# A change to a kernel

A Trainium2 kernel in raw Bass. Each change is traced through the code before it is run; then its result is given, and at the end why.

## The inputs

From the reference program:

~~~python
D_MODEL = 1024
BATCH = 1
SEQ = 512
DEPTH = 2
D_MIX = D_MODEL
D_CONV = D_MIX // 4
D_LRU = D_MIX // 4
D_ATTN = D_MIX // 2
CONV_KERNEL = 31
LRU_HEADS = 4
LRU_HEAD_DIM = D_LRU // LRU_HEADS
LRU_CONV = 4
LRU_C = 8.0
HEAD_DIM = 64
N_Q_HEADS = D_ATTN // HEAD_DIM
N_KV_HEADS = 2
GQA_REP = N_Q_HEADS // N_KV_HEADS
KV_DIM = N_KV_HEADS * HEAD_DIM
WINDOW = 128
BLOCK = 128
REL_BUCKETS = 32
REL_MAX_DIST = 128
D_FF = 2816
ALPHA = (2.0 * DEPTH) ** 0.25
BETA = (8.0 * DEPTH) ** -0.25
LN_EPS = 1e-5
D_IN = 2 * D_CONV + 2 * D_LRU + D_ATTN + 2 * KV_DIM
DEPTH_2 = 1
CTX_LEN = 256
GRID_W = 64
CHUNK = 128
ROWS_PER_CHUNK = CHUNK // GRID_W
EPS = 1e-6
SSD_HEAD_DIM = 64
SSD_HEADS = D_MODEL // SSD_HEAD_DIM
SSD_WIDTH = SSD_HEADS * SSD_HEAD_DIM
SSD_GROUPS = 4
SSD_STATE = 128
SSD_CONV = 3
DT_MIN = 0.001
DT_MAX = 0.1
GN = SSD_GROUPS * SSD_STATE
N_XBC = SSD_WIDTH + 2 * GN
N_SCAN = N_XBC + 2 * SSD_HEADS
MLP_WIDTH = D_MODEL
MLP_GROUP_DIM = 128
N_EXPERTS = 16
def setup_inputs(seed=0):
    out = dict(first_inputs(seed))
    for name, value in second_inputs(seed + 1).items():
        if name != "x":
            out[name + "_2"] = value
    return out
def setup_inputs(seed=0):
    import zlib
    import numpy as np
    out = dict(_drawn_inputs(seed))
    spreads = {}
    factors = {'lru_bx': 8.0, 'attn_sinks': 6.59, 'c_ctx_2': 2.76, 'd_skip_2': 8.0}
    for name, (base, spread) in spreads.items():
        noise = np.random.default_rng([zlib.crc32(name.encode()), seed]).standard_normal(out[name].shape)
        drawn = base * np.exp(spread * noise) if base else spread * noise
        out[name] = __import__('jax').numpy.asarray(drawn.astype(out[name].dtype))
    for name, factor in factors.items():
        out[name] = (out[name] * factor).astype(out[name].dtype)
    return out
~~~

## The kernel

This version passes the check below. Parts that the changes do not touch are left out, as marked.

~~~python
import concourse.bass as bass
from concourse import mybir
from contextlib import ExitStack
import numpy as np
def first_block_program(nc, d, mem):
    f32 = mybir.dt.float32
    ALU, ACT, AX = mybir.AluOpType, mybir.ActivationFunctionType, mybir.AxisListType
    ALPHA = (2.0 * 2) ** 0.25
    L, KT, FT, T = 2, 8, 22, 512
    HEADS, WIN = 8, 128
    SLOTS, HT, HK = 4, T // 2, FT // 2
    ctx = ExitStack()
    with ctx:
        arena, psum, scratch = mem["arena"], mem["psum"], mem["scratch"]
# ... lines 15 to 27 left out
        xT = place(KT, T)
# ... lines 29 to 59 left out
        hid = place(7, HK, HT)
        blocks = [place(5, HT) for _ in range(2)]
# ... lines 62 to 84 left out
        x_sum = r_flat.rearrange("p (c k h t) -> p c k h t", c=2, k=4, h=2)
# ... lines 86 to 88 left out
        def bank(b):
            return psum[:, b, :]
# ... lines 91 to 105 left out
        hid_block = HK * HT
        free_at = hid_at + 5 * hid_block
        finer = [words(at, 4, 2, 128) for at in (hid_at, hid_at + 1024, free_at, free_at + 1024)]
# ... lines 109 to 111 left out
        w_extra = words(x_at, 4, 3, 256)
# ... lines 113 to 116 left out
        s1, s2 = s12[:, 0, :, :], s12[:, 1, :, :]
# ... lines 118 to 128 left out
        def p5_of(i):
            return p5_odd if i % 2 else p5_even
# ... lines 131 to 143 left out
        unit_done, x_ready, silu_done = sem("unit_done"), sem("x_ready"), sem("silu_done")
        sums_ready, xs_ready, hid_ready, first_ready, r_ready = map(sem, (
            "sums_ready", "xs_ready", "hid_ready", "first_ready", "r_ready"))
        cur_ready = sem("cur_ready")
        finer_ready, prod_done, snap_done, mult_done = map(sem, ("finer_ready", "prod_done", "snap_done", "mult_done"))
# ... lines 149 to 162 left out
        UP, OUT = HK, 14
        PARTS = ((0, 3), (3, 3), (6, 3), (9, 2))
        DOWN = 4 * len(PARTS)
        FFN_U, MIX_U = 2 * UP + DOWN, OUT + KT
        LAYER_U = 2 * FFN_U + MIX_U
        def ffn_at(f):
            return f // 2 * LAYER_U + f % 2 * (FFN_U + MIX_U)
        def mix_at(l):
            return l * LAYER_U + FFN_U
        def loads_of(g):
            return 3 if g % LAYER_U in range(FFN_U + OUT, FFN_U + MIX_U) else 2
# ... lines 174 to 186 left out
        def _(sp):
# ... lines 188 to 246 left out
            for l in range(L):
# ... lines 248 to 251 left out
                for a, name in enumerate(("lru_wa", "lru_wx")):
# ... lines 253 to 256 left out
                for n, (kind, t) in enumerate(MIX):
# ... lines 258 to 285 left out
        def _(pool):
# ... lines 287 to 326 left out
            def sum_tiles(l, n):
                for i in range(3):
# ... lines 329 to 335 left out
                    else:
                        for k in (2 * i, 2 * i + 1):
                            pool.drain()
                            last = pool.tensor_tensor(acc, acc, rT[:, k, :], ALU.add)
                last.then_inc(acc_ready, 1)
# ... lines 341 to 358 left out
        def _(pe):
# ... lines 360 to 362 left out
            for j, k in enumerate(NORM_ORDER):
# ... lines 364 to 387 left out
            def norm_stats(n):
# ... lines 389 to 394 left out
                for k in range(6):
                    if k % 2 == 0:
                        pe.wait_ge(sq_ready, n * 5 + k // 2 + 1)
                    small(2, xT[:, k, :], k == 0, False)
# ... lines 399 to 404 left out
                for k in (6, 7):
                    pe.wait_ge(sq_ready, n * 5 + k - 2)
                    mm = small(2, xT[:, k, :], False, k == 7)
# ... lines 408 to 428 left out
                pe.wait_ge(ada_rows_in, 64 * 24)
                for h in range(2):
                    for g in range(4):
                        mm = pe.matmul(psum[:, set_at(3, 0) + 1, 48 * h:48 * h + 48],
                                       ada_rows[0:48, g, h * 128:h * 128 + 128], ident[0:48, 0:48],
                                       start=(g == 0), stop=(g == 3))
                mm.then_inc(ada_tr, 1)
            RAW = (B11, B21, B22)
            def products(b0, wv, sv, k, right, first, last, sums_of=None, only=None):
                left = ((0, 0, wv[:, 0, k, 0, :], B11), (0, HT, wv[:, 1, k, 0, :], B21),
                        (3, 0, sv[:, 2, k, :], B22), (1, 0, sv[:, 1, k, :], T2),
                        (1, HT, wv[:, 1, k, 1, :], T4), (2, 0, sv[:, 0, k, :], T1),
                        (2, HT, wv[:, 0, k, 1, :], T3))
                for i, (b, c, w, x) in enumerate(left):
                    if only is not None and (x in RAW) != only:
                        continue
                    if i == 3 and sums_of is not None:
                        pe.wait_ge(xs_ready, sums_of)
                    mm = pe.matmul(psum[:, b0 + b, c:c + HT], w, right(x), start=(first and c == 0),
                                   stop=last, skip_group_check=True)
                return mm
            def fine_product(b0, w, extra, x, fine, first):
                w = w.rearrange("p f (d k c) -> p f d k c", d=2, c=128)
                extra = extra.rearrange("p s (k c) -> p s k c", c=128)
                for n in range(7):
                    for k in range(2):
                        left, right = ((w[:, 0, 1, k, :], x(2 + k, 0)), (extra[:, 1, k, :], fine[:, 2, k, :]),
                                       (w[:, 1, 1, k, :], fine[:, 3, k, :]), (extra[:, 0, k, :], fine[:, 0, k, :]),
                                       (w[:, 0, 0, k, :], x(k, 0)), (w[:, 1, 0, k, :], fine[:, 1, k, :]),
                                       (extra[:, 2, k, :], x(2 + k, 1)))[n]
                        mm = pe.matmul(psum[:, b0 + n // 4, n % 4 * 128:n % 4 * 128 + 128], left, right,
                                       start=(first and k == 0 and n % 4 == 0), stop=False, skip_group_check=True)
                return mm
            def plain_product(b, w, x, first):
                w = w.rearrange("p f (k c) -> p f k c", c=128)
                for f2 in range(2):
                    for k in range(4):
                        mm = pe.matmul(psum[:, b, f2 * HT:f2 * HT + HT], w[:, f2, k, :], x(k),
                                       start=(first and f2 == 0 and k == 0), stop=False, skip_group_check=True)
                return mm
            def fine_unit(f, i):
                at, j, m = ffn_at(f), f * 10 + i - 1, (i + 1) % 2
                b0 = set_at(f, m)
# ... lines 472 to 492 stand in the diff
                wv, sv = w_blocks(slot, 4), w_sums(m, 4)
                for k in range(4):
                    if k_waits:
                        pe.wait_ge(x_ready, (0, 16, 24, 40)[f] + 2 * k + 2)
                    right = {B11: xT[:, k, 0:HT], B21: xT[:, k + 4, 0:HT], B22: xT[:, k + 4, HT:],
                             T1: x_sum[:, 0, k, 0, :], T3: x_sum[:, 0, k, 1, :],
                             T2: x_sum[:, 1, k, 0, :], T4: x_sum[:, 1, k, 1, :]}
                    mm = products(b0, wv, sv, k, right.get, k == 0, k == 3, f * 4 + k + 1 if k_waits else None)
                mm.then_inc(unit_done, 1)
            def ffn(f):
                at = ffn_at(f)
                for m in range(2):
                    pe.wait_ge(sums_ready, f * FFN_U + m + 1)
                    pe.wait_ge(set_free[m], f * 8 + 1)
                    up_unit(f, m, (at + m) % SLOTS, m == 0)
                for i in range(1, UP):
                    fine_unit(f, i)
                for u in range(DOWN):
                    g = at + 2 * UP + u
                    q, (k0, n) = u // 4, PARTS[u % 4]
                    pe.wait_ge(sums_ready, f * FFN_U + 2 * UP + u + 1)
                    if u % 4 == 0:
                        pe.wait_ge(set_free[q % 2], f * 8 + 7 + q // 2)
                        if q:
                            pe.wait_ge(ada_out, 6 * f + 2 * q)
                    if u == 13:
                        norm_centre(f // 2 * 3 + f % 2 * 2)
                    wv, sv = w_blocks(g % SLOTS, n), w_sums(u % 2, n)
                    if q == 0:
                        pe.wait_ge(mult_done, f * HK + k0 + n)
                    for only in ((True, False) if q == 0 else (None,)):
                        if only is False:
                            pe.wait_ge(hid_ready, f * 4 + u + 1)
                        for k in range(n):
                            mm = products(set_at(f, q % 2), wv, sv, k, lambda b: hid[:, b, k0 + k, :],
                                          k0 + k == 0, k0 + k == HK - 1, None, only)
                    mm.then_inc(unit_done, 1)
                    if u in (1, 2, 4, 6, 8, 10):
                        ada_chunk(f, (u if u > 1 else 0) // 2)
                    if u == 14 and f == 3:
                        ada_columns()
                norm_stats(f // 2 * 3 + f % 2 * 2)
            def scores(l, n):
# ... lines 536 to 581 left out
            def mixer(l):
                def unit(n, j0=0, j1=KT):
# ... lines 584 to 592 left out
                    for t in range(4 if kind == "v" else 1):
                        for j in range(j0, j1):
# ... lines 595 to 597 left out
                            if kind == "v":
                                mm = pe.matmul(bank(side)[:, t * 128:(t + 1) * 128],
                                               xT[:, k, t * 128:(t + 1) * 128], w[:, k, :],
                                               start=(j == 0), stop=(j == KT - 1))
                            else:
                                mm = pe.matmul(bank(mix_bank(n)), w[:, k, :], xT[:, k, :],
# ... lines 604 to 678 left out
        def _(act):
# ... lines 680 to 700 left out
            for j, k in enumerate(NORM_ORDER):
                act.wait_ge(x_tr, j + 1)
                act.copy(xT[:, k, :], bank(6 + j % 2)).then_inc(x_ready, 1)
            act.wait_ge(par2_ok, 1)
            act.activation(silu_c[:, :, 0:2].rearrange("p k w -> p w k"),
                           params2[:, 0:16].rearrange("p (w k) -> p w k", w=2), ACT.Silu).then_inc(silu_ok, 1)
            act.wait_ge(y_in, 1)
            act.activation(lam_y, lam_y, ACT.Exp).then_inc(y_exp, 1)
            act.wait_ge(e_ok, 1)
            act.dma_start(scratch, erow[0:HEADS, :].unsqueeze(1).to_broadcast([HEADS, 128, 3 * WIN]))\
               .then_inc(e_out, 16)
            act.wait_ge(consts, 1)
            def early_squares(n):
                for p in range(3):
                    act.wait_ge(diff_ready, n * 4 + p + 1)
                    act.activation(xT[:, 2 * p:2 * p + 2, :], rT[:, 2 * p:2 * p + 2, :], ACT.Square)\
                       .then_inc(sq_ready, 1)
            def norm(n, g):
                act.wait_ge(diff_ready, n * 4 + 4)
                for k in (6, 7):
                    act.activation(xT[:, k, :], rT[:, k, :], ACT.Square).then_inc(sq_ready, 1)
                act.wait_ge(delta_done, n * 2 + 2)
                act.wait_ge(ada_rows_in, 64 * (6, 6, 12, 18, 18, 24)[n])
                act.activation(dsq, psum[:, NORM_AT[n] + 3, 0:128], ACT.Square).then_inc(delta_sq, 1)
                act.wait_ge(small_var, n + 1)
                act.activation(vstd, vstd, ACT.Sqrt, bias=eps_ln).then_inc(std_ready, 1)
                for j, k in enumerate(NORM_ORDER):
                    act.wait_ge(norm_ready, n * KT + j + 1)
                    act.activation(xT[:, k, :], rT[:, k, :], ACT.Identity, bias=col(LNB + g + k),
                                   scale=col(LNG + g + k)).then_inc(x_ready, 1)
            def ffn(f):
                at = ffn_at(f)
                def first_product(to, g, b0):
                    act.wait_ge(unit_done, g + 1)
                    act.copy(to, psum[:, b0, 0:HT]).then_inc(first_ready, 1)
                def snapshot(to, b0):
                    act.copy(snaps[:, to, :], psum[:, b0:b0 + 2, :].rearrange("p b c -> p (b c)")[:, 0:896])\
                       .then_inc(snap_done, 1)
                def silu(i):
                    if i:
                        act.wait_ge(set_free[(i + 1) % 2], f * 8 + 3 + (i - 1) // 2)
                    else:
                        act.wait_ge(set_free[0], f * 8 + 2)
                    gate, _ = gate_up(i)
                    both = snaps[:, gate:gate + 2, 0:T]
                    act.activation(both, both, ACT.Silu).then_inc(silu_done, 1)
                for m in range(2):
                    first_product(snaps[:, 2 * m, T:T + HT], at + m, set_at(f, m))
# ... lines 749 to 758 stand in the diff
                    act.wait_ge(prod_done, 4 * j + 4)
                    act.wait_ge(mult_done, f * UP + i)
                    snapshot(up + 1, b0)
                    act.wait_ge(unit_done, at + 2 * i + 2)
                    snapshot(up, b0)
                silu(UP - 1)
                n = f // 2 * 3 + f % 2 * 2
                act.activation(junk, eps_ln, ACT.Sqrt)
                for q in range(4):
                    if q == 3:
                        early_squares(n)
                    else:
                        for j in (2 * q, 2 * q + 1):
                            a, b = 6 * f + j, set_at(f, (q + 1) % 2) + j % 2
                            act.wait_ge(ada_mm, a + 1)
                            if a:
                                act.wait_ge(ada_rows_in, 64 * a)
                            act.copy(ada_part, psum[:, b, 0:256]).then_inc(ada_out, 1)
                    first_product(blocks[q % 2][:, 4, :], at + 2 * UP + 4 * q + 3, set_at(f, q % 2))
                norm(n, f % 2 * 16)
            def exps(l, n):
                act.wait_ge(max_ready, l * 4 + n + 1)
                first = 0 if n else WIN
                for h in range(HEADS):
                    p = prob[n][:, h, first:]
                    act.activation(p, p, ACT.Exp, bias=nmx[:, n % 2, h:h + 1],
                                   accum_out=esum[:, n % 2, h:h + 1])
                act.activation(esink[:, n % 2, :], esink[:, n % 2, :], ACT.Exp).then_inc(exp_ready, 1)
            def copies(l, n):
                for r in range(4):
                    act.wait_ge(tr_done, l * 16 + n * 4 + r + 1)
                    first = 0 if n else 1
                    src = psum[:, 2 + r % 2, :].rearrange("p (h f q) -> p h f q", f=2, q=128)
                    act.copy(probT[:, 2 * r:2 * r + 2, first:, :], src[:, :, first:, :])\
                       .then_inc(pt_ready, 1)
            def output(l, n):
                act.wait_ge(o_done, l * 4 + n + 1)
                act.copy(yT[:, 4:8, n * 128:(n + 1) * 128],
                         psum[:, 1, :].rearrange("p (j q) -> p j q", q=128)).then_inc(o_used, 1)
            def mixer(l):
                def put(n):
                    kind, t = MIX[n]
# ... lines 801 to 819 left out
                for t in range(2):
                    last = act.activation(i_gate[:, t, :], bank(6 + t), ACT.Sigmoid, bias=col(BX + t))
                last.then_inc(gates_ready, 1)
                put(9)
                act.drain()
                for t in range(2):
                    act.activation(decay[:, t, :], r_gate[:, t, :], ACT.Exp, scale=col(C8 + t))
                    last = act.activation(mult[:, t, :], r_gate[:, t, :], ACT.Tanh, scale=col(NC8 + t))
                last.then_inc(decay_ready, 1)
# ... lines 829 to 864 left out
        def _(dve):
            def x_sums(k, ready):
                dve.wait_ge(x_ready, ready)
                lo, hi = xT[:, k, :].rearrange("p (h t) -> p h t", h=2), xT[:, k + 4, :]
                dve.tensor_tensor(x_sum[:, 0, k, :, :], xT[:, k:k + 5:4, HT:], lo, ALU.subtract)
                dve.drain()
                dve.tensor_tensor(x_sum[:, 1, k, 0, :], hi[:, HT:], x_sum[:, 0, k, 0, :], ALU.subtract)
                dve.drain()
                dve.tensor_tensor(x_sum[:, 1, k, 1, :], hi[:, 0:HT], x_sum[:, 1, k, 0, :], ALU.subtract)\
                   .then_inc(xs_ready, 1)
            def early_diffs(n):
# ... lines 876 to 878 left out
                for p in range(3):
                    two = rT[:, 2 * p:2 * p + 2, :]
                    dve.tensor_tensor(two, two, centre, ALU.subtract).then_inc(diff_ready, 1)
                if n % 3 == 1:
                    dve.tensor_tensor(rT[:, 6, :], rT[:, 6, :], bank(NORM_AT[n]), ALU.subtract)
                    dve.tensor_tensor(xT[:, 7, :], xT[:, 7, :], bank(NORM_AT[n]), ALU.subtract)
                else:
                    dve.tensor_tensor(xT[:, 6:8, :], xT[:, 6:8, :], centre, ALU.subtract)
                dve.drain()
            def norm(n, f):
                of_delta = bank(NORM_AT[n] + 1).unsqueeze(1).to_broadcast([128, 2, T])
                def minus_delta(k):
                    two = rT[:, k:k + 5:4, :]
                    dve.tensor_tensor(two, two, of_delta, ALU.subtract)
# ... lines 893 to 900 left out
                dve.tensor_tensor(vstd, psum[:, NORM_AT[n] + 2, 0:128], dsq, ALU.subtract).then_inc(small_var, 1)
# ... lines 902 to 928 left out
            def sums(side, slot, n, loaded, done):
                dve.wait_ge(w_ready[slot], loaded)
                if done is not None:
                    dve.wait_ge(unit_done, done)
                wv, sv = w_blocks(slot, n), w_sums(side, n)
                a11, a12, a21, a22 = wv[:, 0, :, 0, :], wv[:, 1, :, 0, :], wv[:, 0, :, 1, :], wv[:, 1, :, 1, :]
                dve.tensor_tensor(sv[:, 0, :, :], a21, a22, ALU.add)
                dve.tensor_tensor(a21, a11, a21, ALU.subtract)
                dve.drain()
                dve.tensor_tensor(sv[:, 1, :, :], sv[:, 0, :, :], a11, ALU.subtract)
                dve.drain()
                dve.tensor_tensor(sv[:, 2, :, :], a12, sv[:, 1, :, :], ALU.subtract).then_inc(sums_ready, 1)
            def first_sums(f, u):
                g = ffn_at(f) + u
                sums(u, g % SLOTS, 4, landed(g), g - 1 if f == 2 else None)
            def collect(m, ready, b0):
                ps = psum[:, b0:b0 + 4, :].rearrange("p b (h t) -> p (b h) t", h=2)
                out = blocks[m]
                dve.wait_ge(first_ready, ready)
                dve.tensor_tensor(out[:, 0:5:4, :], out[:, 4:5, :].to_broadcast([128, 2, HT]), ps[:, 1:3, :],
                                  ALU.add)
                dve.drain()
                dve.tensor_tensor(out[:, 1:4:2, :], out[:, 4:5, :].to_broadcast([128, 2, HT]), ps[:, 4:6, :],
                                  ALU.add)
                dve.drain()
                dve.tensor_tensor(out[:, 1, :], out[:, 1, :], ps[:, 6, :], ALU.add)
                dve.tensor_tensor(out[:, 2:4, :], out[:, 3:4, :].to_broadcast([128, 2, HT]), ps[:, 3:5, :],
                                  ALU.add).then_inc(set_free[m], 1)
            def collect_first(f, m):
                b0 = set_at(f, m)
                ps = psum[:, b0:b0 + 4, :].rearrange("p b (h t) -> p (b h) t", h=2)
                base = snaps_at + 2 * m * 896
                def two(at, step):
                    return arena[:, base + at:base + at + 2 * step].rearrange("p (a b) -> p a b", b=step)[:, :, 0:HT]
                def one(at):
                    return words(base + at, HT)
                def twice(at):
                    return one(at).unsqueeze(1).to_broadcast([128, 2, HT])
                dve.wait_ge(first_ready, f * 6 + m + 1)
                if f == 0 and m:
                    dve.wait_ge(e_out, 16)
                dve.tensor_tensor(two(0, T), twice(T), ps[:, 1:3, :], ALU.add)
                dve.drain()
                dve.tensor_tensor(two(896, HT), twice(T), ps[:, 4:6, :], ALU.add)
# ... lines 973 to 981 stand in the diff
                    dve.tensor_tensor(out[:, 0:2], x[:, :, :, 1, :], low, ALU.subtract)
# ... lines 983 to 996 stand in the diff
            def coarse_third(at, i):
                raw, _ = raw_of(at, i)
                dve.tensor_tensor(s4_of(i), raw[:, 0, 1], s2, ALU.subtract)
            def fine_sums(at, i, which):
                _, base = raw_of(at, i)
                first, step = (base, ada_slot_at + 512 - base) if which == 0 else (base + 2048, 512)
                def of(f2, d2):
                    at = first + f2 * 1024 + d2 * 256
                    return arena[:, at:at + 2 * step].rearrange("p (m s) -> p m s", s=step)[:, :, 0:256]
                a11, a12, a21, a22 = of(0, 0), of(0, 1), of(1, 0), of(1, 1)
                more = w_extra[:, 2 * which:2 * which + 2, :, :]
                dve.tensor_tensor(more[:, :, 0, :], a21, a22, ALU.add)
                dve.tensor_tensor(a21, a11, a21, ALU.subtract)
                dve.drain()
                dve.tensor_tensor(more[:, :, 1, :], more[:, :, 0, :], a11, ALU.subtract)
                dve.drain()
                dve.tensor_tensor(more[:, :, 2, :], a12, more[:, :, 1, :], ALU.subtract).then_inc(sums_ready, 1)
            def unfold(f, i):
                b0 = set_at(f, (i + 1) % 2)
                gate, up = gate_up(i)
                v = four_slots(i)
                def wide(n):
                    return v[:, :, n:n + 1, :].to_broadcast([128, 4, 2, 128])
                dve.wait_ge(snap_done, 5 * (f * 10 + i - 1) + 5)
                dve.tensor_tensor(v[:, :, 0:2, :], wide(4), v[:, :, 0:2, :], ALU.add)
                dve.drain()
                dve.tensor_tensor(v[:, :, 4:6, :], wide(1), v[:, :, 3:6:2, :], ALU.add)
                dve.drain()
                dve.tensor_tensor(v[:, :, 1, :], v[:, :, 4, :], v[:, :, 6, :], ALU.add)
                dve.tensor_tensor(v[:, :, 2:4, :], wide(5), v[:, :, 2:4, :], ALU.add)
                dve.drain()
                both = snaps[:, gate:gate + 2, 0:T]
                dve.tensor_tensor(both, both, psum[:, b0 + 2:b0 + 4, :], ALU.add).then_inc(set_free[(i + 1) % 2], 1)
                dve.tensor_tensor(snaps[:, up + 1, 0:T], snaps[:, up + 1, 0:T], p5_of(i), ALU.add)
            def gated(f, i):
                gate, up = gate_up(i)
                dve.wait_ge(silu_done, f * UP + i + 1)
                dve.drain()
                ins = [snaps[:, s:s + 2, 0:T].rearrange("p h (f t) -> p h f t", f=2) for s in (gate, up)]
                dve.tensor_tensor(hid[:, B11:B11 + 4, i, :].rearrange("p (f h) t -> p h f t", f=2), ins[0], ins[1],
                                  ALU.mult).then_inc(mult_done, 1)
            def ffn(f):
                at = ffn_at(f)
                def hid_sums(part):
                    k0, n = PARTS[part]
                    def of(b, count=1, step=1):
                        return hid[:, b:b + (count - 1) * step + 1:step, k0:k0 + n, :]
                    dve.tensor_tensor(of(T1, 2, 2), of(T3, 2, 2), of(B11, 2), ALU.subtract)
                    dve.drain()
# ... lines 1046 to 1062 stand in the diff
                        collect_first(f, 1)
                    else:
                        unfold(f, i - 1)
                        fine_sums(at, i, 1)
                    if i + 1 < UP:
                        dve.wait_ge(prod_done, 4 * j + 2)
                        coarse_first(at, i + 1)
                    else:
                        n = at + 2 * UP
                        sums(0, n % SLOTS, PARTS[0][1], landed(n), at + 2 * i)
                    gated(f, i - 1)
                    if i + 1 < UP:
                        dve.wait_ge(prod_done, 4 * j + 3)
                        coarse_second(at, i + 1)
                        dve.drain()
                        coarse_third(at, i + 1)
                        dve.drain()
                        fine_sums(at, i + 1, 0)
                n = at + 2 * UP + 1
                dve.wait_ge(unit_done, at + 2 * UP)
                dve.drain()
                hid_sums(0)
                sums(1, n % SLOTS, PARTS[1][1], landed(n), at + 2 * UP)
                hid_sums(1)
                unfold(f, UP - 1)
                n = f // 2 * 3 + f % 2 * 2
                for u in range(DOWN):
                    g, q = at + 2 * UP + u, u // 4
                    if u + 2 < DOWN:
                        sums(u % 2, (g + 2) % SLOTS, PARTS[(u + 2) % 4][1], landed(g + 2), g + 1)
                    elif f == 1 and u + 2 == DOWN:
                        first_sums(f + 1, 0)
                    if u == 0:
                        dve.drain()
                        hid_sums(2)
                        gated(f, UP - 1)
                        dve.drain()
                    if u == 1:
                        hid_sums(3)
                    if u == 12:
                        early_diffs(n)
                    if u == 14 and f == 3:
                        put_modulation(set_at(f, 0) + 1)
                    if u % 4 == 3:
# ... lines 1107 to 1109 left out
                        dve.scalar_tensor_tensor(
                            out=rT[:, 2 * q:2 * q + 2, :].rearrange("p a b -> p (a b)"), in0=two,
                            scalar=0.5 / ALPHA, in1=xT[:, 2 * q:2 * q + 2, :].rearrange("p a b -> p (a b)"),
                            op0=ALU.mult, op1=ALU.add).then_inc(r_ready if q < 3 else diff_ready, 1)
                norm(n, 2 if f == 1 else None)
            def scores(l, n):
# ... lines 1116 to 1125 left out
                dve.tensor_tensor(esink[:, b, :], sink_of[0], mx[:, b, :], ALU.subtract)
# ... lines 1127 to 1137 left out
            def taps(out, pad, n, w, bias, first=0, end=None):
                for c in range(first, n if end is None else end):
                    for t in range(2):
                        src = pad[:, t, c:c + T]
                        if c == 0:
                            last = dve.tensor_scalar(out[:, t, :], src, col(w + t), col(bias + t),
                                                     ALU.mult, ALU.add)
                        else:
                            last = dve.scalar_tensor_tensor(out=out[:, t, :], in0=src,
# ... lines 1147 to 1150 left out
                return last
            sink_of = [None]
            def mixer(l):
# ... lines 1154 to 1173 left out
                for t in range(2):
                    dve.tensor_tensor(conv[:, t, :], conv[:, t, :], bank(2), ALU.subtract)\
# ... lines 1176 to 1198 left out
                for i in range(KT):
                    dve.wait_ge(unit_done, mix_at(l) + OUT + i + 1)
                    dve.scalar_tensor_tensor(out=rT[:, i, :], in0=bank(i % 2), scalar=1.0 / ALPHA,
                                             in1=xT[:, i, :], op0=ALU.mult, op1=ALU.add)\
# ... lines 1203 to 1246 left out
            dve.scalar_tensor_tensor(out=lam_s, in0=lam, scalar=0.0, in1=lam_s, op0=ALU.min,
                                     op1=ALU.subtract)
# ... lines 1249 to 1258 left out
def second_mixer_program(nc, d, mem):
# ... lines 1260 to 1262 left out
    NT, NC, CH = 4, 2, 128
# ... lines 1264 to 1267 left out
    with ctx:
        arena, psum = mem["arena"], mem["psum"]
# ... lines 1270 to 1319 left out
        before = arena[:, scan_at:scan_at + 4096]
# ... lines 1321 to 1343 left out
        HT = T // 2
        wsum = [arena[:, wsum_at + 1536 * i:wsum_at + 1536 * (i + 1)].rearrange("p (s k c) -> p s k c", s=3, c=128)
                for i in range(2)]
        blocks = [arena[:, scan_at + 1280 * i:scan_at + 1280 * (i + 1)].rearrange("p (b t) -> p b t", t=HT)
# ... lines 1348 to 1357 left out
        def bank(b):
            return psum[:, b, :]
# ... lines 1360 to 1371 left out
        unit_done = s["unit_done"]
# ... lines 1373 to 1505 left out
        def _(pe):
# ... lines 1507 to 1573 left out
            def states(k0, some, unit0=None):
                for k, (way, t, _, _) in enumerate(some, k0):
# ... lines 1576 to 1596 left out
            for j, b in enumerate((2, 3, 6, 7)):
# ... lines 1598 to 1726 left out
            def joint_unit(u, x, x_sum):
                m = u % 2
                wv, sv, b0 = w_blocks(u), wsum[m], 4 * m
                for k in range(4):
# ... lines 1731 to 1736 left out
                    right = {B11: x[:, k, 0:HT], B21: x[:, k + 4, 0:HT], B22: x[:, k + 4, HT:],
                             T1: x_sum[:, 0, k, 0, :], T3: x_sum[:, 0, k, 1, :],
                             T2: x_sum[:, 1, k, 0, :], T4: x_sum[:, 1, k, 1, :]}
                    for b, c, w, xb in ((0, 0, wv[:, 0, k, 0, :], B11), (0, HT, wv[:, 1, k, 0, :], B21),
                                        (3, 0, sv[:, 2, k, :], B22), (1, 0, sv[:, 1, k, :], T2),
                                        (1, HT, wv[:, 1, k, 1, :], T4), (2, 0, sv[:, 0, k, :], T1),
                                        (2, HT, wv[:, 0, k, 1, :], T3)):
                        mm = pe.matmul(psum[:, b0 + b, c:c + HT], w, right[xb], start=(k == 0 and c == 0),
# ... lines 1745 to 1762 left out
        def _(act):
            def add_shift(dst, which, n_ready, out_ready):
                for k in range(KT):
                    act.wait_ge(n_ready, k + 1)
                    act.activation(dst[:, k, :], dst[:, k, :], ACT.Identity, bias=mod[:, k, which:which + 1])\
                       .then_inc(out_ready, 1)
            def scan_units(pair0, n, pad, width, dst, tile0=0):
                act.wait_ge(s["pads_ok"], 1)
                with act.Fori(0, n) as i:
                    for side in range(2):
                        act.wait_ge(unit_done, (i + pair0) * 2 + side + 3)
                        act.copy(pad[:, side, 1:1 + width], psum[:, side, 0:width]).then_inc(bank_free[side], 1)
# ... lines 1775 to 1787 left out
            def token_copies(n, round0):
                for r in range(3 * n):
# ... lines 1790 to 1792 left out
                    act.copy(to, bank(6 + r % 2)).then_inc(s["tr_used"], 1)
# ... lines 1794 to 1799 left out
            for j, b in enumerate((2, 3, 6, 7)):
                act.wait_ge(s["ctx_tr"], j + 1)
                act.copy(c_flat[:, j * 512:(j + 1) * 512], bank(b))
# ... lines 1803 to 1829 left out
            def decay_matrices(n):
# ... lines 1831 to 1837 left out
                for way, m, ready in ((1, db, "fb_ready"), (0, df, "ff_ready")):
                    for h in range(4):
                        at = H * way + 4 * g + h
                        last = act.activation(m[:, b, h, :], m[:, b, h, :], ACT.Exp,
                                              bias=nacum[:, c, at:at + 1])
                    last.then_inc(s[ready], 1)
# ... lines 1844 to 1877 left out
            for r in range(2):
                last = act.copy(ws_T[:, 4 * r:4 * r + 4, :].rearrange("p a b -> p (a b)"), bank(2 + r))
            last.then_inc(s["ws_ok"], 1)
# ... lines 1881 to 1899 left out
            for u in range(20):
                act.wait_ge(unit_done, JOINT + u + 3)
                act.copy(blocks[u % 4][:, 4, :], psum[:, 4 * (u % 2), 0:HT]).then_inc(s["first_ok"], 1)
# ... lines 1903 to 1907 left out
        def _(dve):
# ... lines 1909 to 1914 left out
            def normalise(src, dst, root, which, spread, b, width, n_ready):
                dve.wait_ge(spread, 1)
                for k in range(KT):
                    dve.scalar_tensor_tensor(out=dst[:, k, :], in0=src[:, k, :],
                                             scalar=nscale[:, k, which:which + 1], in1=psum[:, b, 0:width],
# ... lines 1920 to 1959 left out
            def scan_units(pair0, n, pad, width, tile0=0):
                with dve.Fori(0, n) as i:
                    for side in range(2):
# ... lines 1963 to 1966 left out
                        for c in (1, 2):
                            dve.drain()
                            last = dve.scalar_tensor_tensor(out=o, in0=pad[:, side, c:c + width], scalar=w[c],
                                                            in1=o, op0=ALU.mult, op1=ALU.add)
                        last.then_inc(s["conv_done"], 1)
# ... lines 1972 to 1992 left out
            def pass_state(k):
# ... lines 1994 to 1999 left out
                b0 = st_banks(k)[0]
                dve.tensor_tensor(new, new, psum[:, b0:b0 + 2, :].rearrange("p a b -> p (a b)"), ALU.add)\
# ... lines 2002 to 2045 left out
            def masked(n):
# ... lines 2047 to 2050 left out
                for m, at, mask in ((df, 2 + 3 * b, mask_f), (db, 3 + 3 * b, mask_b)):
                    last = dve.tensor_tensor(m[:, b, :, :], psum[:, at, :].rearrange("p (h i) -> p h i", i=CH),
                                             mask.unsqueeze(1).to_broadcast([128, 4, CH]), ALU.add)
                last.then_inc(s["tm_ready"], 1)
# ... lines 2055 to 2066 left out
            def skip(n):
# ... lines 2068 to 2070 left out
                for t in range(2):
                    k = 2 * g + t
                    last = dve.scalar_tensor_tensor(out=y[:, k, chunk], in0=xbc[:, k, chunk],
# ... lines 2074 to 2076 left out
                last.then_inc(s["y_used"], 1)
# ... lines 2078 to 2081 left out
            for n in range(NT * G):
# ... lines 2083 to 2093 left out
                if n in (12, 13):
                    for t in (2 * n - 24, 2 * n - 23):
                        last = dve.tensor_scalar(v_tok[:, t, :], v_tok[:, t, :], v_sum[:, t:t + 1], None, ALU.subtract)
                    if n == 13:
                        last.then_inc(s["v_mean"], 1)
# ... lines 2099 to 2117 left out
            def right_sums(x, x_sum, k, ready):
                lo, hi = x[:, k, :].rearrange("p (h t) -> p h t", h=2), x[:, k + 4, :]
                dve.tensor_tensor(x_sum[:, 0, k, :, :], x[:, k:k + 5:4, HT:], lo, ALU.subtract)
                dve.drain()
                dve.tensor_tensor(x_sum[:, 1, k, 0, :], hi[:, HT:], x_sum[:, 0, k, 0, :], ALU.subtract)
                dve.drain()
                dve.tensor_tensor(x_sum[:, 1, k, 1, :], hi[:, 0:HT], x_sum[:, 1, k, 0, :], ALU.subtract)\
                   .then_inc(s[ready], 1)
            def weight_sums(u):
# ... lines 2127 to 2133 left out
                dve.tensor_tensor(a21, a11, a21, ALU.subtract)
                dve.drain()
                dve.tensor_tensor(sv[:, 1, :, :], sv[:, 0, :, :], a11, ALU.subtract)
                dve.drain()
                dve.tensor_tensor(sv[:, 2, :, :], a12, sv[:, 1, :, :], ALU.subtract).then_inc(s["sums_ok"], 1)
            def collect(u):
# ... lines 2140 to 2142 left out
                dve.tensor_tensor(out[:, 0:5:4, :], out[:, 4:5, :].to_broadcast([128, 2, HT]), ps[:, 1:3, :],
                                  ALU.add)
                dve.drain()
                dve.tensor_tensor(out[:, 1:4:2, :], out[:, 4:5, :].to_broadcast([128, 2, HT]), ps[:, 4:6, :],
# ... lines 2147 to 2149 left out
                dve.tensor_tensor(out[:, 2:4, :], out[:, 3:4, :].to_broadcast([128, 2, HT]), ps[:, 3:5, :],
# ... lines 2151 to 2188 left out
            for u in range(20):
# ... lines 2190 to 2206 left out
                elif u % 4 >= 2:
                    j = u // 4
                    gate = blocks[u % 4 - 2][:, 0:4, :].rearrange("p b t -> p (b t)")
                    dve.drain()
                    dve.wait_ge(s["sig_ok"], 2 * j + u % 4 - 1)
                    dve.tensor_tensor(own, own, gate, ALU.mult)
# ... lines 2213 to 2223 left out
def experts_program(nc, d, mem):
# ... lines 2225 to 2227 left out
    PAIRS, SLOTS, UNITS = E // 2, 18, 24
    ctx = ExitStack()
    with ctx:
        arena, psum = mem["arena"], mem["psum"]
# ... lines 2232 to 2302 left out
        def _(sp):
# ... lines 2304 to 2327 left out
            last = UNITS * PAIRS - SLOTS + (2 - UNITS * PAIRS) % SLOTS
            sp.wait_ge(s["unit_used"], used(last))
# ... lines 2330 to 2351 left out
        def _(pe):
# ... lines 2353 to 2396 left out
            for r in range(2):
                for h in range(2):
                    for w, x in enumerate((nscale, mod[:, 24:32, 0])):
# ... lines 2400 to 2488 left out
        def _(act):
# ... lines 2490 to 2497 left out
            act.copy(logit_part, psum[:, 2, :]).then_inc(s["part_ok"], 1)
            def rows_out(rounds):
                for r in rounds:
                    act.wait_ge(s["tok_tr"], r + 1)
                    to = res_tok[:, r // 2, :] if r < 2 * NT else gate_row
                    act.copy(to[:, (r % 2) * 512:(r % 2 + 1) * 512], psum[:, 6 + r % 2, :]).then_inc(s["tok_ok"], 1)
# ... lines 2504 to 2514 left out
            act.copy(by_row.rearrange("p w k -> p (w k)"), psum[:, 5, 0:2 * KT]).then_inc(s["perm_ok"], 1)
            act.drain()
            def gathered(q):
                act.wait_ge(s["xg_tr"], 2 * q + 1)
                for k in range(4):
                    last = act.activation(xg[:, k, :], psum[:, 2, k * 128:(k + 1) * 128], ACT.Identity,
                                          bias=by_row[:, 1, k:k + 1], scale=by_row[:, 0, k:k + 1])
                last.then_inc(s["xg_act"], 1)
            gathered(0)
            for q in range(PAIRS):
# ... lines 2525 to 2528 left out
                act.copy(hidT[:, 0:4, :].rearrange("p k c -> p (k c)"), psum[:, 0, :]).then_inc(s["hT_act"], 1)
# ... lines 2530 to 2541 left out
        def _(dve):
# ... lines 2543 to 2572 left out
            dve.tensor_tensor(aff, aff, amax.unsqueeze(2).to_broadcast([128, NT, E]), ALU.subtract)\
# ... lines 2574 to 2610 left out
            def gathered(q):
# ... lines 2612 to 2614 left out
                for k in range(4, KT):
                    last = dve.tensor_scalar(xg[:, k, :], psum[:, 3, (k - 4) * 128:(k - 3) * 128],
                                             by_row[:, 0, k:k + 1], by_row[:, 1, k:k + 1], ALU.mult, ALU.add)
                last.then_inc(s["xg_dve"], 1)
# ... lines 2619 to 2693 left out
        mem = {"arena": ctx.enter_context(nc.sbuf_tensor("arena", [128, size], f32)),
               "psum": ctx.enter_context(nc.psum_tensor("psum", [128, 8, 512], f32)),
               "scratch": scratch, "size": size}
# ... lines 2697 to 2719 left out
~~~

## The check

Each version is built for the chip and then run in the instruction-level simulator with its race detector on. The run must end, and the outputs must be finite and agree with the reference within bounds. A version can fail by a data race, a semaphore race, a deadlock, NaN or inf, wrong values, a read of memory that it has not written, or a refusal by the build. The simulator fills memory that was never written with NaN and refuses most reads of bytes that still belong to an earlier tile.

## Change 1, to the kernel above

~~~diff
--- before.py
+++ after.py
@@ -472,21 +472,34 @@
                 raw, _ = raw_of(at, i)
                 def of_sum(c, h):
                     return lambda k, q: x_sum[:, c, k, h, q * 128:q * 128 + 128]
-                pe.wait_ge(sums_ready, f * FFN_U + 2 * i + 1)
+                if i == 1:
+                    pe.wait_ge(finer_ready, f * 5 + 2)
+                else:
+                    pe.wait_ge(sums_ready, f * FFN_U + 2 * i + 1)
                 pe.wait_ge(set_free[m], f * 8 + 2 + (i - 1) // 2)
                 if i == 1:
-                    pe.wait_ge(finer_ready, f + 1)
-                fine_product(b0, raw[:, 0, 0], w_extra[:, 0], lambda k, q: xT[:, k, q * 128:q * 128 + 128],
-                             finer[0], True).then_inc(prod_done, 1)
-                plain_product(b0 + 3, s1, lambda k: x_sum[:, 0, k, 0, :], True).then_inc(prod_done, 1)
-                pe.wait_ge(snap_done, 5 * j + 1)
+                    plain_product(b0 + 3, s1, lambda k: x_sum[:, 0, k, 0, :], True).then_inc(prod_done, 1)
+                    pe.wait_ge(sums_ready, f * FFN_U + 2 * i + 1)
+                    fine_product(b0, raw[:, 0, 0], w_extra[:, 0], lambda k, q: xT[:, k, q * 128:q * 128 + 128],
+                                 finer[0], True).then_inc(prod_done, 1)
+                    pe.wait_ge(finer_ready, f * 5 + 3)
+                    pe.wait_ge(snap_done, 5 * j + 2)
+                else:
+                    fine_product(b0, raw[:, 0, 0], w_extra[:, 0], lambda k, q: xT[:, k, q * 128:q * 128 + 128],
+                                 finer[0], True).then_inc(prod_done, 1)
+                    plain_product(b0 + 3, s1, lambda k: x_sum[:, 0, k, 0, :], True).then_inc(prod_done, 1)
+                    pe.wait_ge(snap_done, 5 * j + 1)
                 fine_product(b0, s2, w_extra[:, 1], of_sum(1, 0), finer[1], False).then_inc(prod_done, 1)
                 plain_product(b0 + 2, raw[:, 0, 1], lambda k: xT[:, k + 4, 0:HT], True).then_inc(unit_done, 1)
                 pe.wait_ge(sums_ready, f * FFN_U + 2 * i + 2)
                 pe.wait_ge(snap_done, 5 * j + 3)
+                if i == 1:
+                    pe.wait_ge(finer_ready, f * 5 + 4)
                 fine_product(b0, raw[:, 1, 0], w_extra[:, 2], of_sum(0, 1), finer[2], False).then_inc(prod_done, 1)
                 plain_product(b0 + 3, s4_of(i), lambda k: xT[:, k + 4, HT:], False)
                 pe.wait_ge(snap_done, 5 * j + 4)
+                if i == 1:
+                    pe.wait_ge(finer_ready, f * 5 + 5)
                 fine_product(b0, raw[:, 1, 1], w_extra[:, 3], of_sum(1, 1), finer[3], False).then_inc(unit_done, 1)
             def up_unit(f, m, slot, k_waits):
                 b0 = set_at(f, m)
@@ -749,10 +762,16 @@
                 for i in range(1, UP):
                     j, b0 = f * 10 + i - 1, set_at(f, (i + 1) % 2)
                     gate, up = gate_up(i)
-                    act.wait_ge(prod_done, 4 * j + 1)
-                    snapshot(gate, b0)
-                    act.wait_ge(prod_done, 4 * j + 2)
-                    act.copy(p5_of(i), bank(b0 + 3)).then_inc(snap_done, 1)
+                    if i == 1:
+                        act.wait_ge(prod_done, 4 * j + 1)
+                        act.copy(p5_of(i), bank(b0 + 3)).then_inc(snap_done, 1)
+                        act.wait_ge(prod_done, 4 * j + 2)
+                        snapshot(gate, b0)
+                    else:
+                        act.wait_ge(prod_done, 4 * j + 1)
+                        snapshot(gate, b0)
+                        act.wait_ge(prod_done, 4 * j + 2)
+                        act.copy(p5_of(i), bank(b0 + 3)).then_inc(snap_done, 1)
                     act.wait_ge(prod_done, 4 * j + 3)
                     snapshot(gate + 1, b0)
                     silu(i - 1)
@@ -973,9 +992,10 @@
                 dve.drain()
                 dve.tensor_tensor(one(896), one(896), ps[:, 6, :], ALU.add)
                 dve.tensor_tensor(two(HT, 896), twice(896 + HT), ps[:, 3:5, :], ALU.add).then_inc(set_free[m], 1)
-            def finer_x(f):
-                for n, x4 in enumerate((xT[:, 0:4, 0:HT], x_sum[:, 1, :, 0, :], x_sum[:, 0, :, 1, :],
-                                        x_sum[:, 1, :, 1, :])):
+            def finer_x(*which):
+                x4s = xT[:, 0:4, 0:HT], x_sum[:, 1, :, 0, :], x_sum[:, 0, :, 1, :], x_sum[:, 1, :, 1, :]
+                for n in which:
+                    x4 = x4s[n]
                     out = finer[n].rearrange("p t (k c) -> p t k c", c=128) if len(finer[n].shape) == 3 else finer[n]
                     x = x4.rearrange("p (d k) (q c) -> p d k q c", d=2, q=2)
                     low = x4[:, 0:2, :].rearrange("p k (q c) -> p q k c", q=2)
@@ -983,14 +1003,13 @@
                     dve.drain()
                     dve.tensor_tensor(out[:, 2], x[:, 1, :, 1, :], out[:, 0], ALU.subtract)
                     dve.drain()
-                    last = dve.tensor_tensor(out[:, 3], x[:, 1, :, 0, :], out[:, 2], ALU.subtract)
-                last.then_inc(finer_ready, 1)
+                    dve.tensor_tensor(out[:, 3], x[:, 1, :, 0, :], out[:, 2], ALU.subtract).then_inc(finer_ready, 1)
             def coarse_first(at, i):
                 raw, _ = raw_of(at, i)
                 for m in range(2):
                     dve.wait_ge(w_ready[(at + 2 * i + m) % SLOTS], landed(at + 2 * i + m))
                 dve.tensor_tensor(s1, raw[:, 1, 0], raw[:, 1, 1], ALU.add)
-                dve.tensor_tensor(raw[:, 1, 0], raw[:, 0, 0], raw[:, 1, 0], ALU.subtract)
+                return dve.tensor_tensor(raw[:, 1, 0], raw[:, 0, 0], raw[:, 1, 0], ALU.subtract)
             def coarse_second(at, i):
                 raw, _ = raw_of(at, i)
                 dve.tensor_tensor(s2, s1, raw[:, 0, 0], ALU.subtract)
@@ -1046,17 +1065,18 @@
                     dve.tensor_tensor(of(T2), of(B22), of(T1), ALU.subtract)
                     dve.drain()
                     dve.tensor_tensor(of(T4), of(B21), of(T2), ALU.subtract).then_inc(hid_ready, 1)
-                finer_x(f)
-                coarse_first(at, 1)
-                dve.drain()
+                finer_x(0)
+                coarse_first(at, 1).then_inc(finer_ready, 1)
+                collect_first(f, 0)
                 coarse_second(at, 1)
                 dve.drain()
+                fine_sums(at, 1, 0)
+                finer_x(1)
                 dve.wait_ge(unit_done, at + 1)
                 coarse_third(at, 1)
-                collect_first(f, 0)
-                dve.drain()
-                fine_sums(at, 1, 0)
+                finer_x(2)
                 fine_sums(at, 1, 1)
+                finer_x(3)
                 for i in range(1, UP):
                     j = f * 10 + i - 1
                     if i == 1:
~~~

### Trace

1. Diff, in order.
 - PE `fine_unit`, i == 1: the first wait becomes `finer_ready >= f*5+2`. `plain_product(b0+3, s1, ..)` runs before the first `fine_product`, which waits for `sums_ready`. New waits are `f*5+3` with `snap_done 5*j+2`, then `f*5+4` and `f*5+5`.
 - ACT `ffn`, i == 1: the copy of bank b0+3 to `p5_of(1)` comes before `snapshot(gate, b0)`.
 - DVE `finer_x(*which)`: processes chosen indices and increments `finer_ready` once per index.
 - `coarse_first`: returns its last instruction.
 - DVE `ffn` prologue: new order is finer_x(0), coarse_first with an increment, collect_first(f,0), coarse_second, drain, fine_sums(0), finer_x(1), wait, coarse_third, finer_x(2), fine_sums(1), finer_x(3).

2. `finer_ready` count. Per f, the increments are finer_x(0) → 5f+1, coarse_first → 5f+2, finer_x(1) → 5f+3, finer_x(2) → 5f+4, finer_x(3) → 5f+5. For f=0 the PE waits are 2, 3, 4, 5, and for f=3 they are 17, 18, 19, 20. All printed increments come from one in-order engine, the DVE. The value 5f+2 implies finer[0] and s1. The counts agree with the five per f.

3. Does any wait form a cycle? For f=0, `up_unit(0)` needs sums 1 and set_free[0] >= 1, neither tied to `finer_ready` in the printed lines. ACT's `first_product` waits for `unit_done >= at+1`, then raises `first_ready` to 1, and DVE `collect_first(f,0)` waits for that. It gives set_free[0] its step to 2, which `fine_unit(1)` (m=0) wants as `f*8+2+0`. PE then wants sums 3, given by fine_sums(0), and later sums 4, given by fine_sums(1). DVE reaches both without needing `prod_done`. In the loop, DVE waits for `first_ready` f*6+2 in collect_first(f,1), which depends only on unit 1 of the coarse pair. `prod_done` reaches 4j+2 once both first products are done. No cycle appears.

4. `prod_done` and `snap_done` at i=1, f=0 (j=0). Value 1 is the plain product and 2 the fine product. ACT waits for 1, copies bank b0+3 (snap 1), waits for 2, and snapshots banks b0 and b0+1 (snap 2). Meanwhile PE writes b0 and b0+1 while ACT reads b0+3, which are different banks. PE then waits for snap 2 before accumulating onto b0 and b0+1. `plain_product(b0+2, ..)` touches neither. The later `plain_product(b0+3, s4_of(i), ..)` waits for 5*j+3, past the p5 copy. DVE's `coarse_first(at, 2)` overwrites s1 only after `prod_done >= 2`, which covers the plain read of s1. `coarse_second(at, 2)` overwrites s2 after 3. The swap is consistent at i=1, and i=2 to 10 keep the old branch.

5. Start values. `products`-style `start` flags: plain on b0+3 has first True at its own bank, and fine has start at n=0 and n=4, banks b0 and b0+1. Separate banks mean the swapped issue order cannot clear the other group's bits. The Trainium skill's page on PSUM says a `first_mm` clears only the bank holding the output. That question closes.

6. DVE same-engine visibility. `coarse_second` reads s1 and the drain after `coarse_first` is gone. `collect_first` contains `dve.drain()` three times, after s1 was issued, so s1 has landed. `coarse_second` is followed by a drain before fine_sums(0) reads s2. fine_sums(1) reads raw[:,1,0], written by `coarse_first`, with many drains between.

7. Was the `unit_done >= at+1` wait needed by fine_sums(0), which now precedes it and writes `w_extra`? `collect_first` waits for `first_ready`, whose ACT copy itself followed `unit_done >= at+1`. The order survives transitively.

8. Data order of `coarse_third` against fine_sums(0). The quoted code is `s4_of(i) <- raw[:, 0, 1] - s2`. Before the change this ran ahead of fine_sums(0); now it follows. What does fine_sums(0) overwrite? With which == 0, `first, step = (base, ada_slot_at + 512 - base)`, so m=0 is at base and m=1 is at ada_slot_at+512. `a21 = of(1, 0)` lies at +1024, 256 words wide. `dve.tensor_tensor(a21, a11, a21, ALU.subtract)` replaces it in place for both m.

9. Is the m=1 block s2? The definition lines of `s12` are left out, but `fine_product(b0, s2, w_extra[:, 1], ..)` uses `more = w_extra[:, 0:2]` as the extra sums, so slot 1 holds the sums of s2. `fine_product` also reads `w[:, 1, 0, k, :]` against `fine[:, 1, k, :]`, the transformed a21 with its matching finer input. That product requires s2's [f=1, d=0] quarter to be a11 - a21 in place. For which == 1, step 512 from base+2048 covers raw[:,1,0] and raw[:,1,1], and their extras are `w_extra[:, 2]` and `[:, 3]`, the same convention. So m=1 of which == 0 is s2.

10. Values at i=1. After `coarse_second`, s2 holds quarters q11, q12, q21, q22. After fine_sums(0), the f=1, d=0 quarter holds q11 - q21. `coarse_third` then forms s4 there as raw01 - (q11 - q21) instead of raw01 - q21. The error is 2*q21 - q11, of weight size, over 256 contraction rows and 128 output columns. finer_x(1) drains in between, so the altered value has landed on every schedule.

11. Does anything repair it? s4 goes to `plain_product(b0 + 3, s4_of(i), lambda k: xT[:, k + 4, HT:], False)`, whose form is plain with no finer input, so it needs the untransformed coarse sum. The loop for i+1 keeps `coarse_third`, drain, `fine_sums(.., 0)`, which confirms the required order. Only i=1 is wrong, in all four f.

12. Race on s2? DVE's `coarse_third` and PE both only read it after sums_ready 3. s4 is written before finer_x(2), and PE waits for 5f+4 before reading it. fine_sums(1) alters raw[:,1,*] while PE reads raw[:,0,*]. No hazard is found, and all words are written and finite.

13. Effect. The bad bank feeds the ACT snapshot(up+1) or the final psum add in `unfold`, then gate and up for one of 11 units in each of four FFNs. The deviation is of the order of the activations themselves, not rounding. Placement lines of p5, s4 and w_extra are left out, but the finding does not rest on them. Forecast: the semaphores hold, the run ends finite, and the outputs differ from the reference.

Verdict before the run: it gives wrong values (chance of passing: 4 in 100).

### Result

The version failed with a data race.

~~~text
RaceCondition: Single-core race (core 0)
WRITE(arena) without proper synchronization with prior op READ(arena) which is DVE instruction #71, but this WRITE is only synchronized with DVE instructions through #70. The current op is SDMA packets on HWDGE queue of SP (qSPDynamicHW) engines 0,1,2,3,4,5,6,7,8,9,10,11,12,13,14,15 (#13 on engine 0).
Prior Instruction I-8848 : DVE TensorTensor wait:S[unit_done]>=1 out=[dt.float32@arena_set+16770:[[53000, 128], [1, 1024]]] in=[dt.float32@arena_set+13186:[[53000, 128], [1024, 2], [1, 512]], dt.float32@arena_set+25405:[[53000, 128], [1024, 2], [1, 512]]] op=AluOpType.subtract 
Current Instruction I-99 :  SP DMACopy out=[dt.float32@arena_set+12674:[[53000, 128], [128, 8], [1, 128]], R64[SP_bcreg0_lo:SP_bcreg0_hi]] in=[dt.float32@in_ffn_w_gate_dram_set:R[SP_tmp_97][[2816, 128], [360448, 8], [1, 128]], R64[SP_bcreg0_lo:SP_bcreg0_hi]] queue=qSPDynamicHW mode=Copy oob_is_err=True cce_op=AluOpType.bypass single_packet=False ant_dge_precooked=True  update:S[w_ready2]+=16
~~~

## Trying a fix

The DVE TensorTensor I-8848, #71, is `coarse_third(at, 1)`: it waits for unit_done>=1 and reads `raw[:, 0, 1]` from 13186, 512 words past the slot base 12674. I-99 is the SP reload of that slot and writes 12674 to 13697. The reload likely waits for the release of the gate unit, the `unit_done` of `plain_product(b0 + 2, ..)`. PE reaches it after `sums_ready` from `fine_sums(at, 1, 0)` and `finer_ready` f*5+3 from `finer_x(1)`, DVE #70. The change put `coarse_third` behind both. Its read must precede an increment that the release counts. It must also precede `fine_sums(at, 1, 0)`, which replaces a quarter of s2, as steps 8 to 11 found. A longer PE wait would cure only the race, so moving the call is right.

~~~diff
--- before.py
+++ after.py
@@ -1071,8 +1071,9 @@
                 coarse_second(at, 1)
                 dve.drain()
+                dve.wait_ge(unit_done, at + 1)
+                coarse_third(at, 1)
+                dve.drain()
                 fine_sums(at, 1, 0)
                 finer_x(1)
-                dve.wait_ge(unit_done, at + 1)
-                coarse_third(at, 1)
                 finer_x(2)
                 fine_sums(at, 1, 1)
~~~

`coarse_third` now reads both inputs before the `sums_ready` increment that PE needs for the gate unit, so the reload is ordered after it, and s4 is formed from untouched s2. All counts stay as they were. The moved wait adds no cycle, because `collect_first(f, 0)` already depends on the same `unit_done`. The remaining risk is the earlier `p5_of(1)` copy, or a `finer` or `w_extra` overlap in placement lines left out; the printed orders look sound. Chance of passing: 86 in 100.

The patched version passed the check.

The run confirms that no race or wrong value is left in the checked runs; the patched version was not run on a chip. The patch cures both faults and keeps the split `finer_ready` signal and the early plain product. It gives up running `fine_sums(at, 1, 0)` and `finer_x(1)` ahead of `coarse_third`. The drain copies the loop's order; no run tested it alone. That the reload waits for the gate unit's `unit_done` is a guess at left-out SP lines.

## Why change 1 failed

The deciding rule, from the message and the code, is that a refill must be ordered after every reader of the slot. In the kernel before the change, the `sums_ready` increment from `fine_sums(at, 1, 0)` stood after `coarse_third`, so PE's wait for it covered the read too. The second fault has its own rule, from the code: a plain product needs s4 formed before `fine_sums` transforms s2. On a chip nothing orders the refill and the read, though the PE products leave slack; harm is possible. The s2 fault would give wrong values on every schedule (not run).

The trace in hindsight. Step 12 failed. It asked "Race on s2?" and closed with "No hazard is found" after looking at s2, s4 and `raw[:,1,*]`. It never asked who overwrites the other operand, `raw[:, 0, 1]`, which lies in a weight slot that is refilled. The short wait, `f * 5 + 3`, was visible in the printed PE lines before the run.

Steps 8 to 11 hold: the operand at 25405 with step 1024 agrees with an s2 interleaved in 512-word pieces. The run of change 1 stopped at the race before any values were compared, and the patch cures both faults by moving one call, so no run tested the s2 fault alone.

Step 6 counted three drains in `collect_first`; two are printed, and they suffice. Step 13 named an ACT snapshot as a route for the bad bank, but snapshots read b0 and b0+1. Bank b0+3 enters through the `unfold` add of `b0 + 2:b0 + 4`, so the s4 error reaches gate+1. It does not reach up, as step 13 said: `up + 1` takes `p5_of(1)`, which is copied before the s4 product is added. Step 13's "the semaphores hold" rested on step 12.

To carry over. When a change moves a read of a recycled slot later on its engine, or splits the signal that another engine waits for, check that the slot's release still follows that read. Do this for each operand, not just the one under suspicion.
